# Moving the expert-key lookup of the PEER selection from the vector engine to GpSimd, with rotating match buffers and a shorter early phase

A Trainium2 kernel in raw Bass, reviewed for correctness before it was run.

## The reference

~~~python
import math
import jax
import jax.numpy as jnp
from jax import lax
import numpy as np
D_MODEL = 1024
BATCH = 1
SEQ = 512
DEPTH = 1
ATTN_HEADS = 8
HEAD_DIM = 64
ATTN_WIDTH = ATTN_HEADS * HEAD_DIM
MOBA_BLOCK = 256
MOBA_TOPK = 3
MOBA_QCHUNK = 128
REL_BUCKETS = 32
REL_MAX_DISTANCE = 2048
GMLP_WIDTH = D_MODEL // 2
GMLP_GROUPS = 8
GMLP_GROUP_DIM = GMLP_WIDTH // GMLP_GROUPS
GMLP_CHUNK = 128
PEER_HEADS = 8
PEER_NKEYS = 128
PEER_EXPERTS = PEER_NKEYS * PEER_NKEYS
PEER_QDIM = 128
PEER_HALF = PEER_QDIM // 2
PEER_TOPK = 16
PEER_TOKCHUNK = 128
IN_WIDTH = 3 * ATTN_WIDTH + 2 * GMLP_WIDTH + 2 * D_MODEL
NORM_EPS = 1e-6
NEG_INF = -1e30
kernel_name = "hybrid_moba_gmlp_peer_block"
def rms_norm(x, g):
    xf = x.astype(jnp.float32)
    y = xf * lax.rsqrt(jnp.mean(xf * xf, axis=-1, keepdims=True) + NORM_EPS)
    return (y * g.astype(jnp.float32)).astype(x.dtype)
def layer_norm(x, g, b):
    xf = x.astype(jnp.float32)
    mu = jnp.mean(xf, axis=-1, keepdims=True)
    xc = xf - mu
    var = jnp.mean(xc * xc, axis=-1, keepdims=True)
    y = xc * lax.rsqrt(var + NORM_EPS) * g.astype(jnp.float32) + b.astype(jnp.float32)
    return y.astype(x.dtype)
def t5_bucket(rel):
    max_exact = REL_BUCKETS // 2
    n = jnp.maximum(rel, 0)
    nf = jnp.maximum(n, max_exact).astype(jnp.float32)
    large = max_exact + (jnp.log(nf / max_exact) / math.log(REL_MAX_DISTANCE / max_exact)
                         * (REL_BUCKETS - max_exact)).astype(jnp.int32)
    large = jnp.minimum(large, REL_BUCKETS - 1)
    return jnp.where(n < max_exact, n, large)
def moba_attention(q, k, v, rel_bias):
    B, S, H, dh = q.shape
    nb = -(-S // MOBA_BLOCK)
    pad = nb * MOBA_BLOCK - S
    q = q.transpose(0, 2, 1, 3)
    k = jnp.pad(k.transpose(0, 2, 1, 3), ((0, 0), (0, 0), (0, pad), (0, 0)))
    v = jnp.pad(v.transpose(0, 2, 1, 3), ((0, 0), (0, 0), (0, pad), (0, 0)))
    kb = k.reshape(B, H, nb, MOBA_BLOCK, dh)
    vb = v.reshape(B, H, nb, MOBA_BLOCK, dh)
    scale = dh ** -0.5
    q_blk = jnp.arange(S) // MOBA_BLOCK
    n_slots = min(MOBA_TOPK, nb - 1)
    if n_slots > 0:
        k_mean = jnp.mean(kb.astype(jnp.float32), axis=3)
        score = jnp.einsum('bhsd,bhnd->bhsn', q.astype(jnp.float32), k_mean)
        fully_past = jnp.arange(nb)[None, :] < q_blk[:, None]
        score = jnp.where(fully_past, score, NEG_INF)
        _, sel = lax.top_k(score, n_slots)
    else:
        sel = jnp.zeros((B, H, S, 0), jnp.int32)
    sel_valid = jnp.arange(n_slots)[None, :] < q_blk[:, None]
    nc = S // MOBA_QCHUNK
    q_c = q.reshape(B, H, nc, MOBA_QCHUNK, dh).transpose(2, 0, 1, 3, 4)
    sel_c = sel.reshape(B, H, nc, MOBA_QCHUNK, n_slots).transpose(2, 0, 1, 3, 4)
    valid_c = sel_valid.reshape(nc, MOBA_QCHUNK, n_slots)
    rb = rel_bias.T.astype(jnp.float32)
    b_ix = jnp.arange(B)[:, None, None]
    h_ix = jnp.arange(H)[None, :, None]
    offs = jnp.arange(MOBA_BLOCK)
    def one_chunk(args):
        qc, selc, validc, ci = args
        q_pos = ci * MOBA_QCHUNK + jnp.arange(MOBA_QCHUNK)
        own = (ci * MOBA_QCHUNK) // MOBA_BLOCK
        k_own = lax.dynamic_index_in_dim(kb, own, axis=2, keepdims=False)
        v_own = lax.dynamic_index_in_dim(vb, own, axis=2, keepdims=False)
        rel = q_pos[:, None] - (own * MOBA_BLOCK + offs)[None, :]
        lg = (jnp.einsum('bhqd,bhkd->bhqk', qc, k_own).astype(jnp.float32) * scale
              + rb[:, t5_bucket(rel)])
        logits = [jnp.where(rel >= 0, lg, NEG_INF)]
        for j in range(n_slots):
            idx = selc[..., j]
            k_j = kb[b_ix, h_ix, idx]
            rel_j = q_pos[:, None] - (idx[..., None] * MOBA_BLOCK + offs)
            lg = (jnp.einsum('bhqd,bhqkd->bhqk', qc, k_j).astype(jnp.float32) * scale
                  + rb[h_ix[..., None], t5_bucket(rel_j)])
            logits.append(jnp.where(validc[:, j][:, None], lg, NEG_INF))
        p = jax.nn.softmax(jnp.concatenate(logits, axis=-1), axis=-1).astype(vb.dtype)
        out = jnp.einsum('bhqk,bhkd->bhqd', p[..., :MOBA_BLOCK], v_own)
        for j in range(n_slots):
            v_j = vb[b_ix, h_ix, selc[..., j]]
            out = out + jnp.einsum('bhqk,bhqkd->bhqd',
                                   p[..., (j + 1) * MOBA_BLOCK:(j + 2) * MOBA_BLOCK], v_j)
        return out
    out = lax.map(one_chunk, (q_c, sel_c, valid_c, jnp.arange(nc)))
    return out.transpose(1, 0, 3, 2, 4).reshape(B, S, H * dh)
def spatial_gating(z_u, z_v, ln_g, ln_b, w_s, b_s):
    B, S, _ = z_u.shape
    u = jax.nn.gelu(z_u)
    v = layer_norm(jax.nn.gelu(z_v), ln_g, ln_b)
    nch = S // GMLP_CHUNK
    vc = v.reshape(B, nch, GMLP_CHUNK, GMLP_GROUPS, GMLP_GROUP_DIM)
    causal = jnp.tril(jnp.ones((GMLP_CHUNK, GMLP_CHUNK), dtype=bool))
    w = jnp.where(causal, w_s, jnp.zeros((), w_s.dtype)).astype(v.dtype)
    mixed = jnp.einsum('gts,bnsgc->bntgc', w, vc) + b_s.T[:, :, None].astype(v.dtype)
    return u * mixed.reshape(B, S, GMLP_WIDTH)
def token_mixing(h, w_in, gmlp_ln_g, gmlp_ln_b, gmlp_w_s, gmlp_b_s, rel_bias,
                 w_branch_attn, w_branch_gmlp, w_out):
    B, S, _ = h.shape
    proj = h @ w_in
    a3 = 3 * ATTN_WIDTH
    cuts = [ATTN_WIDTH, 2 * ATTN_WIDTH, a3, a3 + GMLP_WIDTH, a3 + 2 * GMLP_WIDTH,
            a3 + 2 * GMLP_WIDTH + D_MODEL]
    q, k, v, z_u, z_v, g_attn, g_gmlp = jnp.split(proj, cuts, axis=-1)
    heads = (B, S, ATTN_HEADS, HEAD_DIM)
    y_attn = moba_attention(q.reshape(heads), k.reshape(heads), v.reshape(heads), rel_bias)
    y_gmlp = spatial_gating(z_u, z_v, gmlp_ln_g, gmlp_ln_b, gmlp_w_s, gmlp_b_s)
    merged = (jax.nn.sigmoid(g_attn) * (y_attn @ w_branch_attn)
              + jax.nn.sigmoid(g_gmlp) * (y_gmlp @ w_branch_gmlp))
    return merged @ w_out
def peer_ffn(h, w_query, sub_keys, expert_u, expert_v):
    B, S, D = h.shape
    T = B * S
    x = h.reshape(T, D)
    q = (x @ w_query).reshape(T, PEER_HEADS, 2, PEER_HALF).astype(jnp.float32)
    sk = sub_keys.astype(jnp.float32)
    s1 = jnp.einsum('thd,kd->thk', q[:, :, 0], sk[0])
    s2 = jnp.einsum('thd,kd->thk', q[:, :, 1], sk[1])
    v1, i1 = lax.top_k(s1, PEER_TOPK)
    v2, i2 = lax.top_k(s2, PEER_TOPK)
    cand = (v1[..., :, None] + v2[..., None, :]).reshape(T, PEER_HEADS, PEER_TOPK * PEER_TOPK)
    sc, flat = lax.top_k(cand, PEER_TOPK)
    e = (jnp.take_along_axis(i1, flat // PEER_TOPK, axis=-1) * PEER_NKEYS
         + jnp.take_along_axis(i2, flat % PEER_TOPK, axis=-1))
    g = jax.nn.softmax(sc, axis=-1).astype(h.dtype)
    nchunk = T // PEER_TOKCHUNK
    def one_chunk(args):
        xc, ec, gc = args
        u = expert_u[ec]
        a = jax.nn.gelu(jnp.einsum('cd,chkd->chk', xc, u))
        return jnp.einsum('chk,chkd->cd', gc * a, expert_v[ec])
    out = lax.map(one_chunk, (x.reshape(nchunk, PEER_TOKCHUNK, D),
                              e.reshape(nchunk, PEER_TOKCHUNK, PEER_HEADS, PEER_TOPK),
                              g.reshape(nchunk, PEER_TOKCHUNK, PEER_HEADS, PEER_TOPK)))
    return out.reshape(B, S, D)
def setup_inputs(seed: int = 0) -> dict:
    key = jax.random.key(seed)
    ks = jax.random.split(key, 24)
    f32 = jnp.float32
    L = DEPTH
    def nrm(k, shape, scale):
        return jax.random.normal(k, shape, f32) * scale
    return {
        "x": nrm(ks[0], (BATCH, SEQ, D_MODEL), 1.0),
        "c": nrm(ks[1], (BATCH, D_MODEL), 1.0),
        "ada_w": nrm(ks[2], (L, D_MODEL, 6 * D_MODEL), 0.5 * D_MODEL ** -0.5),
        "ada_b": nrm(ks[3], (L, 6 * D_MODEL), 0.02),
        "pre_g1": 1.0 + nrm(ks[4], (L, D_MODEL), 0.02),
        "post_g1": 1.0 + nrm(ks[5], (L, D_MODEL), 0.02),
        "w_in": nrm(ks[6], (L, D_MODEL, IN_WIDTH), D_MODEL ** -0.5),
        "gmlp_ln_g": 1.0 + nrm(ks[7], (L, GMLP_WIDTH), 0.02),
        "gmlp_ln_b": nrm(ks[8], (L, GMLP_WIDTH), 0.02),
        "gmlp_w_s": nrm(ks[9], (L, GMLP_GROUPS, GMLP_CHUNK, GMLP_CHUNK), GMLP_CHUNK ** -0.5),
        "gmlp_b_s": 1.0 + nrm(ks[10], (L, GMLP_GROUPS, GMLP_CHUNK), 0.02),
        "rel_bias": nrm(ks[11], (REL_BUCKETS, ATTN_HEADS), 0.5),
        "w_branch_attn": nrm(ks[12], (L, ATTN_WIDTH, D_MODEL), ATTN_WIDTH ** -0.5),
        "w_branch_gmlp": nrm(ks[13], (L, GMLP_WIDTH, D_MODEL), GMLP_WIDTH ** -0.5),
        "w_out": nrm(ks[14], (L, D_MODEL, D_MODEL), D_MODEL ** -0.5),
        "pre_g2": 1.0 + nrm(ks[15], (L, D_MODEL), 0.02),
        "post_g2": 1.0 + nrm(ks[16], (L, D_MODEL), 0.02),
        "peer_w_query": nrm(ks[17], (L, D_MODEL, PEER_HEADS * PEER_QDIM), D_MODEL ** -0.5),
        "peer_sub_keys": nrm(ks[18], (L, 2, PEER_NKEYS, PEER_HALF), PEER_HALF ** -0.5),
        "peer_u": nrm(ks[19], (L, PEER_EXPERTS, D_MODEL), D_MODEL ** -0.5),
        "peer_v": nrm(ks[20], (L, PEER_EXPERTS, D_MODEL), D_MODEL ** -0.5),
    }
def reference(x, c, ada_w, ada_b, pre_g1, post_g1, w_in, gmlp_ln_g, gmlp_ln_b,
              gmlp_w_s, gmlp_b_s, rel_bias, w_branch_attn, w_branch_gmlp, w_out,
              pre_g2, post_g2, peer_w_query, peer_sub_keys, peer_u, peer_v):
    cond = jax.nn.silu(c)
    for l in range(DEPTH):
        mod = cond @ ada_w[l] + ada_b[l]
        sh1, sc1, gt1, sh2, sc2, gt2 = jnp.split(mod[:, None, :], 6, axis=-1)
        h = rms_norm(x, pre_g1[l]) * (1.0 + sc1) + sh1
        y = token_mixing(h, w_in[l], gmlp_ln_g[l], gmlp_ln_b[l], gmlp_w_s[l], gmlp_b_s[l],
                         rel_bias, w_branch_attn[l], w_branch_gmlp[l], w_out[l])
        x = x + gt1 * rms_norm(y, post_g1[l])
        h = rms_norm(x, pre_g2[l]) * (1.0 + sc2) + sh2
        y = peer_ffn(h, peer_w_query[l], peer_sub_keys[l], peer_u[l], peer_v[l])
        x = x + gt2 * rms_norm(y, post_g2[l])
    return x
_drawn_inputs = setup_inputs
def setup_inputs(seed=0):
    import zlib
    import numpy as np
    out = dict(_drawn_inputs(seed))
    spreads = {}
    factors = {'gmlp_ln_g': 3.466, 'gmlp_ln_b': 3.648, 'gmlp_b_s': 2.87, 'post_g2': 8.0}
    for name, (base, spread) in spreads.items():
        noise = np.random.default_rng([zlib.crc32(name.encode()), seed]).standard_normal(out[name].shape)
        drawn = base * np.exp(spread * noise) if base else spread * noise
        out[name] = jnp.asarray(drawn.astype(out[name].dtype))
    for name, factor in factors.items():
        out[name] = (out[name] * factor).astype(out[name].dtype)
    return out
~~~

## The kernel before

This version passed the check below.

Parts that the change does not touch are left out, as marked.

~~~python
from contextlib import ExitStack
import math
import numpy as np
import concourse.bass as bass
from concourse import mybir
P = 128
D = 1024
S = 512
NT = S // P
KD = D // P
HALF = 512
H, DH = 8, 64
AW = H * DH
GW = D // 2
G, GD = 8, 64
BUCKETS, MAX_DIST = 32, 2048
PH, NK, QD = 8, 128, 128
TOPK = 16
EPS = 1e-6
NEG = -1e30
LOWEST = -3.0e38
F32 = mybir.dt.float32
F32R = mybir.dt.float32r
U32 = mybir.dt.uint32
ALU = mybir.AluOpType
ACT = mybir.ActivationFunctionType
AX = mybir.AxisListType.X
N_ADA, N_IN = 6 * D // HALF, (3 * AW + 2 * GW + 2 * D) // HALF
ADA_FIRST = 4
BLOCKS = [("ada", b) for b in range(ADA_FIRST)]
for _b in range(N_IN):
    BLOCKS += [("in", _b)] + [("ada", b) for b in (ADA_FIRST + 2 * _b, ADA_FIRST + 2 * _b + 1) if b < N_ADA]
BLOCKS += [(kind, b) for kind in ("branch", "out") for b in range(2)]
BLOCK_NO = {block: n for n, block in enumerate(BLOCKS)}
N_BLK = len(BLOCKS)
RING = 3
GRP = 4
DT = NT - 1
DS = DT * P
STEP = 4
N_STEP = NK // STEP
CORNER = 4
CANDS = CORNER * TOPK + (TOPK - CORNER) * CORNER
EARLY = 20
POOL_ROWS = 2
def bucket_onehot():
    n = (S - 1) - np.arange(2 * S)
    exact = BUCKETS // 2
    nf = np.maximum(n, exact).astype(np.float32)
    large = exact + (np.log(nf / np.float32(exact)) / np.float32(math.log(MAX_DIST / exact))
                     * np.float32(BUCKETS - exact)).astype(np.int32)
    b = np.where(n < exact, n, np.minimum(large, BUCKETS - 1))
    hot = (np.arange(BUCKETS)[:, None] == b[None, :]) & (n >= 0)[None, :]
    return np.concatenate([hot, (n < 0)[None, :]]).astype(np.float32)
GATE_BLK = 5
def gate_jobs(a, b):
    return [("in", GATE_BLK + n // 4, n % 4) for n in range(a, b)]
def gates_before(h):
    at = 4 + 2 * h if h < 4 else 8 + h
    return gate_jobs(at, at + 1)
def gates_behind(h):
    return gate_jobs(5 + 2 * h, 6 + 2 * h) if h < 4 else []
JOBS = {}
for _names in (
# ... lines 65 to 68 left out
    [job for kind, b in BLOCKS[ADA_FIRST:BLOCK_NO["in", GATE_BLK]] for job in
     ([("in", b, j) for j in range(4)] if kind == "in" else [("ada", b)])],
    gate_jobs(0, 2), [("mix", q) for q in range(4)], [("s", 0, i) for i in range(NT)],
    gate_jobs(2, 4), [("gT", t) for t in range(NT)],
# ... lines 73 to 85 left out
NORMS = [(0, t) for t in range(NT)] + [(1, 0), (1, 1), (2, 0), (2, 1), (1, 2), (1, 3), (2, 2), (2, 3)] \
    + [(3, t) for t in range(NT)]
NORM_NO = {norm: n + 1 for n, norm in enumerate(NORMS)}
def build(nc, x, c, ada_w, ada_b, rows_g, w_in, ln_gb, w_s, b_s, rel, w_branch, w_out, w_query, keys,
  u_exp, u_by_key, v_exp, hot, ident_in, anti_in, out):
    bias_dram = nc.dram_tensor("bias_scratch", [H, 2 * S], F32, kind="Internal").ap()
    ctx = ExitStack()
    with ctx:
        def sb(name, shape, dt=F32):
            return ctx.enter_context(nc.sbuf_tensor(name, shape, dt))
        def sem(name):
            return ctx.enter_context(nc.semaphore(name))
        base_byte = -(-nc.sbuf_base // 64) * 64
        def at(name, kb, shape, dt=F32):
            t = nc.alloc_sbuf_tensor_at(name, shape, dt, offset=base_byte + int(kb * 1024))
            return t[tuple(slice(None) for _ in shape)]
# ... lines 102 to 128 left out
        gg = at("gg", 191.5, [P, NT, D])
        flipped = at("flipped", 191.5, [P, H, S])
        h2_0 = at("h2_0", 20, [P, D])
        pqT = at("pqT", 24, [P, PH, P])
        acc0 = at("acc0", 28, [P, D])
        skb = at("skb", 32, [P, 2 * NK])
        junk2 = at("junk2", 87.5, [P, D])
        picks = [at(f"picks{t}", kb, [P, 3, P]) for t, kb in enumerate((175.5, 99.5, 101, 177))]
        h2T = at("h2T", 119.5, [P, KD, S])
        wq = at("wq", 135.5, [P, 2, KD, HALF])
        cands = at("cands", 167.5, [P, PH, CANDS])
        top = at("top", 171, [P, 2 * PH, TOPK])
        top_i = at("top_i", 172, [P, 2 * PH, TOPK], U32)
        best = at("best", 173, [P, PH, TOPK])
        shifted = at("shifted", 173.5, [P, 2, P])
        match = at("match", 28, [P, 4 * TOPK, TOPK])
        starts = at("starts", 102.5, [P, P])
        expd = [at(f"expd{e}", kb, [P, P]) for e, kb in enumerate((91.5, 103, 108.5, 109))]
        h2 = at("h2", 175.5, [P, NT, D])
        scores = at("scores", 191.5, [P, 2, PH, 2 * NK])
        early, late = (at(f"lists{e}", kb, [P, 1280]) for e, kb in enumerate((92, 103.5)))
        def places_of(t):
            m = early if t < 2 else late
            return (m[:, 0:384].bitcast(U32).rearrange("p (n h k) -> p n h k", n=3, h=PH),
                    m[:, 384:768].rearrange("p (n h k) -> p n (h k)", n=3, h=PH),
                    m[:, 768:1024].rearrange("p (a s) -> p a s", a=2),
                    m[:, 1024:1280].rearrange("p (n k) -> p n k", n=2 * PH))
        iota_f = small[:, 224:240]
        esum, einv = small[:, 240:248], small[:, 248:256]
        split_at = 183.5
        h2_hi = at("h2_hi", split_at, [P, KD, DS], F32R)
        h2_lo = at("h2_lo", split_at + 12, [P, KD, DS], F32R)
        picksT = at("picksT", 178.5, [P, 3, DS])
        idx0 = at("idx0", 183, [P, P], U32)
        gate0 = picks[0][:, 2, :]
        apart = at("apart", 32, [P, 4, P])
        hot1 = [at(f"hot1_{r}", kb, [P, 4, P]) for r, kb in enumerate((163.5, 165.5, 167.5, 169.5))]
        hot2 = [at(f"hot2_{r}", kb, [P, 4, P]) for r, kb in enumerate((24, 26, 171.5, 32))]
        lane_i = at("lane_i", 174.5, [P, P], mybir.dt.int32)
        lane = at("lane", 175, [P, P])
        staged = [at("staged0", 35.5, [P, NK, P]), at("staged1", 99.5, [P, NK, P])]
        u_raw = at("u_raw", 99.5, [P, STEP, KD, P])
        v_raw = at("v_raw", 115.5, [P, STEP, D])
# ... lines 172 to 187 left out
        def mod(row):
            return gate2[:, :] if row == 5 else mods5[:, row, :]
        def cols(a, n=1):
            return small[:, a:a + n]
        sumsq, ms, rstd = (lambda k, t: cols(4 * k + t)), (lambda k, t: cols(16 + 4 * k + t)), \
            (lambda k, t: cols(32 + 4 * k + t))
# ... lines 194 to 207 left out
        banks = [ctx.enter_context(nc.psum_tensor(f"bank{i}", [P, HALF], F32)) for i in range(8)]
# ... lines 209 to 225 left out
        def group(kind):
            return [j for j in JOBS if j[0] == kind]
        x_in = [sem(f"x_in{t}") for t in range(NT)]
        c_in, ada_b_in, gains_in, ident_landed, ln_in, ws_in, bs_in = (
            sem(n) for n in ("c_in", "ada_b_in", "gains_in", "ident_landed", "ln_in", "ws_in", "bs_in"))
        hot_in, rel_in, rel_mask, bias_out, bias_in, keys_in = (
            sem(n) for n in ("hot_in", "rel_in", "rel_mask", "bias_out", "bias_in", "keys_in"))
        blk_in = [sem(f"blk_in{r}") for r in range(RING)]
        cond_exp, cond_ready, sq_ready, rstd_ready, pool_const, pool_chain, dve_chain = (
            sem(n) for n in ("cond_exp", "cond_ready", "sq_ready", "rstd_ready", "pool_const", "pool_chain",
                             "dve_chain"))
        h_ready, v_var, v_rs, v_normed, ws_masked, yg_ready, max_ready, exp_ready, p_ready = (
            sem(n) for n in ("h_ready", "v_var", "v_rs", "v_normed", "ws_masked", "yg_ready", "max_ready",
                             "exp_ready", "p_ready"))
        merged, x_new, h2_ready, idx_ready = (sem(n) for n in ("merged", "x_new", "h2_ready", "idx_ready"))
        wq_in, expd_ready, h2_hi_done, h2_lo_done, picks_ready, hot1_act, hot2_pool, hots_dve, apart_done = (
            sem(n) for n in ("wq_in", "expd_ready", "h2_hi_done", "h2_lo_done", "picks_ready", "hot1_act",
                             "hot2_pool", "hots_dve", "apart_done"))
        w_full, w_staged, picks_copied = sem("w_full"), sem("w_staged"), sem("picks_copied")
        picked, merge_read, own_gelu_done, y_taken = (
            sem(n) for n in ("picked", "merge_read", "own_gelu_done", "y_taken"))
        w_stored = [sem(f"w_stored{i}") for i in range(2)]
        u_raw_in, v_raw_in, w_row_in = ([sem(f"{n}{q}") for q in range(STEP)]
                                        for n in ("u_raw_in", "v_raw_in", "w_row_in"))
        u_hi_done, u_lo_done, v_hi_done, v_lo_done, a_full, gel_done, gated_done, g_hi_done, g_lo_done, v_done = (
            sem(n) for n in ("u_hi_done", "u_lo_done", "v_hi_done", "v_lo_done", "a_full", "gel_done",
                             "gated_done", "g_hi_done", "g_lo_done", "v_done"))
        idx_u_set, idx_v_set, u_rows_in, v_rows_in, u_rows_used, v_rows_used, coef_tick, acc_tick = (
            sem(n) for n in ("idx_u_set", "idx_v_set", "u_rows_in", "v_rows_in", "u_rows_used", "v_rows_used",
                             "coef_tick", "acc_tick"))
        chunks_summed, mods_ready = sem("chunks_summed"), sem("mods_ready")
        out_ready, out_stored = sem("out_ready"), sem("out_stored")
        dve_tick, pool_passed, scores_read = sem("dve_tick"), sem("pool_passed"), sem("scores_read")
        w_dram = nc.dram_tensor("w_scratch", [P, NK, DS], F32, kind="Internal").ap()
        DS_GROUPS = P // 4
        v_rows_by = v_exp.rearrange("(i b) d -> b i d", b=NK)
        def turn(j, q):
            return j // STEP + 1
        class Blocks:
            def __init__(self, array, axis):
                self.array, self.axis = array, axis
            def __getitem__(self, b):
                at_b = slice(b, b + 1) if isinstance(b, int) else bass.ds(b, 1)
                if self.axis == 0:
                    return self.array[at_b].rearrange("o p n -> (o p) n")
                return self.array[:, at_b].rearrange("p o n -> p (o n)")
        u_blocks, v_blocks, w_rows = Blocks(u_by_key, 0), Blocks(v_rows_by, 0), Blocks(w_dram, 1)
        def blk(n):
            return ring[:, n % RING]
        def landed(eng, *block):
            n = BLOCK_NO[block]
            eng.wait_ge(blk_in[n % RING], 16 * (n // RING + 1))
            return blk(n)
        sources = {"ada": ada_w, "in": w_in, "branch": w_branch, "out": w_out}
        w_src = [sources[kind][:, b * HALF:(b + 1) * HALF].rearrange("(k p) n -> p k n", p=P) for kind, b in BLOCKS]
        def last_reader(n):
            kind, b = BLOCKS[n]
            return {"ada": ("ada", b), "in": ("in", b, 3), "branch": ("bg", NT - 1, b), "out": ("y", NT - 1, b)}[kind]
        block = ctx.enter_context(nc.Block())
        @block.sync
        def _(sp):
# ... lines 287 to 345 left out
            for t in range(NT):
                sp.wait_ge(out_ready, t + 1)
                sp.dma_start(out[0, t * P:(t + 1) * P, :], acc0 if t == 0 else y_out[:, t - 1])\
                    .then_inc(out_stored, 16)
            sp.wait_ge(out_stored, 16 * NT)
        @block.gpsimd
        def _(pool):
            chain = [0]
            def link(ins):
                chain[0] += 1
                ins.then_inc(pool_chain, 1)
                pool.wait_ge(pool_chain, chain[0])
            def norm(k, t):
                pool.wait_ge(sq_ready, NORM_NO[k, t])
                link(pool.tensor_scalar(ms(k, t), sumsq(k, t), 1.0 / D, EPS, ALU.mult, ALU.add))
                pool.tensor_tensor(rstd(k, t), ms(k, t), mhalf, ALU.pow).then_inc(rstd_ready, 1)
            pool.memset(rel_sb, NEG).then_inc(rel_mask, 1)
            link(pool.memset(mhalf, -0.5))
            link(pool.iota(iota_i, pattern=[[1, TOPK]], base=0, channel_multiplier=0))
            stored(pool, ("ext", 0), ("ext", 1))
            pool.dma_start(bias_dram, ext).then_inc(bias_out, 16)
            for t in range(NT):
                norm(0, t)
            pool.wait_ge(bias_out, 16)
            pool.dma_start(flipped, bass.AP(bias_dram.tensor, 0, [[1, P], [2 * S, H], [1, S]]))\
                .then_inc(bias_in, 16)
            pool.dma_start(ln_row, ln_gb.partition_broadcast(P)).then_inc(ln_in, 16)
            multiplied(pool, *group("ada"))
            pool.dma_start(wsT[:, :, :], w_s).then_inc(ws_in, 16)
            pool.wait_ge(ws_in, 16)
            pool.affine_select(out=wsT[:, :, :], in_=wsT[:, :, :], compare_op=ALU.is_ge, fill=0.0, base=0,
                               pattern=[[0, G], [1, P]], channel_multiplier=-1).then_inc(ws_masked, 1)
            for t in range(NT):
                pool.wait_ge(v_var, t + 1)
                link(pool.tensor_scalar(v_ms(t), mv(t)[:, 1:2], 1.0, EPS, ALU.mult, ALU.add))
                pool.tensor_tensor(v_rstd(t), v_ms(t), mhalf, ALU.pow).then_inc(v_rs, 1)
            multiplied(pool, *group("ba"))
            pool.dma_start(skb, keys).then_inc(keys_in, 16)
            for k, t in NORMS[NT:3 * NT]:
                norm(k, t)
            pool.memset(one, 1.0).then_inc(pool_const, 1)
            link(pool.iota(lane_i, pattern=[[1, P]], base=0, channel_multiplier=0))
            pool.tensor_copy(lane, lane_i).then_inc(pool_const, 1)
            def gather(table, rows, ix, signal):
                for s in range(GRP):
                    pool.indirect_dma_start(out=rows[:, s], out_offset=None, in_=table,
                                            in_offset=bass.IndirectOffsetOnAxis(ap=ix[:, s:s + 1], axis=0))\
                        .then_inc(signal, 16)
            def group_of(n):
                return idx0[:, n * GRP:(n + 1) * GRP] if isinstance(n, int) else idx0[:, bass.ds(n * GRP, GRP)]
            def gate_rows(n, g, r, token, some):
                slots = 2 if len(some) == 4 else 4
                if not isinstance(g, int) or g >= 2:
                    pool.wait_ge(w_full, g - (slots - 1))
                    pool.nop().then_inc(pool_passed, 1)
                if not isinstance(n, int) or n:
                    pool.wait_ge(hot2_pool, n)
                    pool.nop().then_inc(pool_passed, 1)
                four = slice(token, token + 4) if isinstance(token, int) else bass.ds(token, 4)
                pool.tensor_copy(four_picks, picksT[:, 1:3, four]).then_inc(picks_copied, 1)
                pool.wait_ge(picks_copied, n + 1)
                pool.nop().then_inc(pool_passed, 1)
                for j in some:
                    ins = pool.tensor_scalar(hot2[r][:, j], lane, four_picks[:, 0, j:j + 1], four_picks[:, 1, j:j + 1],
                                             ALU.is_equal, ALU.mult)
                ins.then_inc(hot2_pool, 1)
            pool.wait_ge(pool_const, 2)
            stored(pool, ("kT", 1))
            for g in range(2):
                gate_rows(g, g, g, 4 * g, range(4))
            with pool.Fori(1, EARLY // 2) as m:
                for r in range(2):
                    gate_rows(m * 2 + r, m * 2 + r, r, m * 8 + 4 * r, range(4))
            stored(pool, ("kT", 2), ("kT", 3))
            pool.wait_ge(hot1_act, EARLY)
            with pool.Fori(EARLY // 4, DT * DS_GROUPS // 4) as m:
                for e in range(2):
                    gate_rows(m * 2 + (EARLY // 2 + e), m * 4 + (2 * e + 1), 2 * e + 1, m * 16 + (8 * e + 4),
                              range(4 - POOL_ROWS, 4))
            multiplied(pool, *group("h2T"))
            pool.wait_ge(idx_ready, 1)
            pool.wait_ge(w_stored[0], 32)
            pool.wait_ge(w_stored[1], 32)
            pool.tensor_copy(idx_u, group_of(0)).then_inc(idx_u_set, 1)
            pool.wait_ge(idx_u_set, 1)
            gather(u_exp, u_rows, idx_u, u_rows_in)
            pool.tensor_copy(idx_v, group_of(0)).then_inc(idx_v_set, 1)
            pool.wait_ge(idx_v_set, 1)
            gather(v_exp, v_rows, idx_v, v_rows_in)
# ... lines 435 to 449 left out
            for t in range(NT):
                norm(3, t)
        @block.tensor
        def _(pe):
# ... lines 454 to 562 left out
            for t in range(NT):
                cut = slice(t * P, (t + 1) * P)
                pe.wait_ge(h2_ready, t + 1)
                for f in range(2):
                    rows = h2_0 if t == 0 else h2[:, t]
                    transposes(("h2T", t, f), [rows[:, (4 * f + k) * P:(4 * f + k + 1) * P] for k in range(4)])
                stored(pe, ("h2T", t, 0), ("h2T", t, 1))
                for f in range(2):
                    o = start("pq", t, f)
                    for j in range(4):
                        for k in range(KD):
                            last = pe.matmul(o[:, j * P:(j + 1) * P], wq[:, f, k, j * P:(j + 1) * P], h2T[:, k, cut],
                                             start=(k == 0), stop=(k == KD - 1))
                    full(last, "pq", t, f)
                stored(pe, ("pq", t, 0), ("pq", t, 1))
                for q in range(4):
                    o = start("sc", t, q)
                    for e in range(2):
                        last = pe.matmul(o[:, e * 256:(e + 1) * 256], pqT[:, 2 * q + e, :], skb,
                                         start=True, stop=True)
                    full(last, "sc", t, q)
                if t + 2 < NT:
                    mixer_out(t + 2)
            def picks_across(t):
                pe.wait_ge(picks_ready, t + 1)
                transposes(("kT", t), [picks[t][:, a, :] for a in range(3)])
            picks_across(1)
            stored(pe, *[j for j in JOBS if JOBS[j] >= JOBS["kT", 1] - 7 and j not in (("kT", 2), ("kT", 3))])
            def spread(g, place, share):
                r = place % 2
                if share is None:
                    pe.wait_ge(hot1_act, g + 1)
                    pe.wait_ge(hot2_pool, g + 1)
                else:
                    pe.wait_ge(hots_dve, g - (EARLY - 1))
                    if r == 1:
                        pe.wait_ge(hot2_pool, share + 1)
                if isinstance(g, int):
                    if g >= 2:
                        pe.wait_ge(w_staged, g - 1)
                else:
                    pe.wait_ge(w_staged, g - 1)
                for j in range(4):
# ... lines 606 to 608 left out
            for g in range(2):
                spread(g, g, None)
            with pe.Fori(1, EARLY // 2) as m:
                for r in range(2):
                    spread(m * 2 + r, r, None)
            pe.wait_ge(w_staged, EARLY)
            picks_across(2)
            picks_across(3)
            stored(pe, ("kT", 2), ("kT", 3))
            with pe.Fori(EARLY // 4, DT * DS_GROUPS // 4) as m:
                for q in range(4):
                    spread(m * 4 + q, q, m * 2 + (EARLY // 2 + q // 2))
            def first(j, r):
                pe.wait_ge(u_lo_done, j + 1)
                if not isinstance(j, int) or j >= 2:
                    pe.wait_ge(gel_done, j - 1)
                o = banks[6 + r][:, 0:DS]
# ... lines 626 to 657 left out
        def _(act):
            def quads(a, t, f):
                return a[:, 4 * f:4 * f + 4, t * P:(t + 1) * P]
            def four(o):
                return o[:, :].rearrange("p (k t) -> p k t", k=4)
            def squares(k, t, a, spare):
# ... lines 664 to 674 left out
            for t in range(NT):
                for f in range(2):
                    o = take(act, "hT", t, f)
                    act.activation(quads(hT, t, f), four(o), ACT.Copy).then_inc(free("hT", t, f), 1)
            for h in range(H):
                o = take(act, "bt", h)
# ... lines 681 to 709 left out
            for t in range(NT):
                o = take(act, "gT", t)
                act.activation(ygT[:, :, t * P:(t + 1) * P], four(o), ACT.Copy).then_inc(free("gT", t), 1)
            for h in range(H):
                if h + 1 < H:
# ... lines 715 to 728 left out
            for t in range(NT):
                for f in range(2):
                    if (t, f) == (0, 0):
                        multiplied(act, ("pv", H - 1))
                    o = take(act, "mT", t, f)
                    act.activation(quads(mT, t, f), four(o), ACT.Copy, scale=0.5).then_inc(free("mT", t, f), 1)
            def mixer_out(t):
                for f in range(2):
# ... lines 737 to 759 left out
            for t in range(NT):
                for f in range(2):
                    o = take(act, "h2T", t, f)
                    act.activation(quads(h2T, t, f), four(o), ACT.Copy).then_inc(free("h2T", t, f), 1)
                if t:
                    multiplied(act, *[("sc", t - 1, q) for q in range(4)])
                for f in range(2):
                    o = take(act, "pq", t, f)
                    act.activation(pqT[:, 4 * f:4 * f + 4, :], four(o), ACT.Copy).then_inc(free("pq", t, f), 1)
                if t >= 2:
                    act.wait_ge(scores_read, t - 1)
# ... lines 771 to 892 left out
        def _(dve):
            chain = [0]
            def link(ins):
                chain[0] += 1
                ins.then_inc(dve_chain, 1)
# ... lines 898 to 902 left out
            for k in range(KD):
                dve.tensor_copy(cond[:, k, :], scol[:, k:k + 1].to_broadcast([P, P])).then_inc(cond_ready, 1)
            dve.wait_ge(ada_b_in, 32)
            def plus_bias(b):
                o = take(dve, "ada", b)
                half = mod(b // 2)[:, (b % 2) * HALF:(b % 2 + 1) * HALF]
                dve.tensor_tensor(half, o[:, :], half, ALU.add).then_inc(free("ada", b), 1)
            def with_gain(row, gain, one):
                link(dve.scalar_tensor_tensor(mod(row), mod(row), one, gains[:, gain, :], ALU.add, ALU.mult))
# ... lines 912 to 917 left out
            for t in range(NT):
                dve.wait_ge(rstd_ready, t + 1)
                link(dve.scalar_tensor_tensor(nat[:, t, :], xr[:, t, :], rstd(0, t), mod(1),
                                              ALU.mult, ALU.mult))
                dve.tensor_tensor(nat[:, t, :], nat[:, t, :], mod(0), ALU.add).then_inc(h_ready, 1)
            for kind, b in BLOCKS[ADA_FIRST:BLOCK_NO["in", GATE_BLK]]:
                if kind == "ada":
# ... lines 925 to 946 left out
            for t in range(NT):
                dve.wait_ge(v_rs, t + 1)
                link(dve.tensor_scalar(zv[:, t, :], zv[:, t, :], mv(t)[:, 0:1], v_rstd(t), ALU.subtract, ALU.mult))
                link(dve.tensor_tensor(zv[:, t, :], zv[:, t, :], ln_row[:, 0, :], ALU.mult))
                dve.tensor_tensor(zv[:, t, :], zv[:, t, :], ln_row[:, 1, :], ALU.add).then_inc(v_normed, 1)
            dve.wait_ge(v_normed, NT)
            dve.wait_ge(bs_in, 16)
# ... lines 954 to 964 left out
            def biased(h):
                if h >= 2:
                    multiplied(dve, *[("pT", h - 2, i) for i in range(NT)])
                for i in range(NT):
# ... lines 969 to 972 left out
                    dve.nop().then_inc(free("s", h, i), 1)
                    dve.tensor_scalar(nmx(h, i), mx(h, i), -1.0, None, ALU.mult).then_inc(max_ready, 1)
            def normed(h):
                for i in range(NT):
                    dve.wait_ge(exp_ready, NT * h + i + 1)
                    link(dve.reciprocal(rinv(h, i), rsum(h, i)))
                    dve.tensor_scalar(prob(h, i), prob(h, i), rinv(h, i), None, ALU.mult).then_inc(p_ready, 1)
            stored(dve, *group("bt"))
            biased(0)
# ... lines 982 to 986 left out
            for t in range(NT):
                for f in range(2):
# ... lines 989 to 995 left out
                    stored(dve, ("ba", t, f), ("bg", t, f))
                    dve.tensor_tensor(ga[:, t, cut], ga[:, t, cut], gg[:, t, cut], ALU.add).then_inc(merged, 1)
            dve.nop().then_inc(merge_read, 1)
            def x_step(t):
                dve.wait_ge(rstd_ready, NORM_NO[1, t])
                dve.wait_ge(x_in[t], 32)
                link(dve.scalar_tensor_tensor(nat[:, t, :], nat[:, t, :], rstd(1, t), mod(2), ALU.mult, ALU.mult))
                dve.tensor_tensor(xr[:, t, :], xr[:, t, :], nat[:, t, :], ALU.add).then_inc(x_new, 1)
            def h2_step(t):
                rows = h2_0 if t == 0 else h2[:, t]
                dve.wait_ge(rstd_ready, NORM_NO[2, t])
                link(dve.scalar_tensor_tensor(rows, xr[:, t, :], rstd(2, t), mod(4), ALU.mult, ALU.mult))
                dve.tensor_tensor(rows, rows, mod(3), ALU.add).then_inc(h2_ready, 1)
            ticks = [0]
            def tick(ins):
                ticks[0] += 1
                ins.then_inc(dve_tick, 1)
            def settled():
                dve.wait_ge(dve_tick, ticks[0])
            def pick(t):
# ... lines 1016 to 1048 left out
                tick(ins)
                settled()
                for h in range(PH):
                    dve.max_index(place[:, 0, h, 0:8], best[:, h, 0:8], cands[:, h])
                    ins = dve.match_replace(cands[:, h], best[:, h, 0:8], cands[:, h], LOWEST)
                tick(ins)
                settled()
                for h in range(PH):
                    ins = dve.max(best[:, h, 8:16], cands[:, h])
                tick(ins)
                settled()
                if t >= 2:
                    dve.wait_ge(expd_ready, t - 1)
                tick(dve.tensor_tensor(shifted[:, t % 2].rearrange("p (h k) -> p h k", h=PH), best,
                                       best[:, :, 0:1].to_broadcast([P, PH, TOPK]), ALU.subtract))
                for h in range(PH):
                    ins = dve.max_index(place[:, 0, h, 8:16], best[:, h, 8:16], cands[:, h])
                tick(ins)
                settled()
                dve.nop().then_inc(picked, 1)
                for n, by in ((1, 4), (2, 2)):
                    ins = dve.tensor_single_scalar(place[:, n], place[:, 0], by, ALU.logical_shift_right)
                tick(ins)
                settled()
                tick(dve.tensor_copy(place_n, place))
                settled()
                i_of, j_of = pair[:, 0], pair[:, 1]
                tick(dve.scalar_tensor_tensor(i_of, place_n[:, 2], -float(TOPK - CORNER), place_n[:, 1],
                                              ALU.add, ALU.max))
                settled()
                tick(dve.tensor_scalar(starts, i_of, float(CORNER), float(CORNER * (TOPK - CORNER)),
                                       ALU.mult, ALU.add))
                settled()
                tick(dve.scalar_tensor_tensor(starts, i_of, float(TOPK), starts, ALU.mult, ALU.min))
                settled()
                tick(dve.tensor_tensor(j_of, place_n[:, 0], starts, ALU.subtract))
                settled()
                for a in range(2):
                    for half in range(2):
                        heads = slice(4 * half, 4 * half + 4)
                        rows = slice(4 * TOPK * half, 4 * TOPK * half + 4 * TOPK)
                        wide = [P, 4 * TOPK, TOPK]
                        tick(dve.tensor_tensor(match, iota_f.unsqueeze(1).to_broadcast(wide),
                                               pair[:, a, rows].unsqueeze(2).to_broadcast(wide), ALU.is_equal))
                        settled()
                        four = match.rearrange("p (h s) j -> p h s j", h=4)
                        tick(dve.tensor_tensor(four, four,
                                               top_f.rearrange("p (h a) j -> p h a j", a=2)[:, heads, a]
                                               .unsqueeze(2).to_broadcast([P, 4, TOPK, TOPK]), ALU.mult))
                        settled()
                        tick(dve.tensor_reduce(picks[t][:, a, rows], match, AX, ALU.add))
                        settled()
            def divide(t):
                dve.wait_ge(expd_ready, t + 1)
                heads = expd[t].rearrange("p (h k) -> p h k", h=PH)
                tick(dve.tensor_reduce(esum, heads, AX, ALU.add))
                settled()
                tick(dve.reciprocal(einv, esum))
                settled()
                dve.tensor_tensor(picks[t][:, 2, :].rearrange("p (h k) -> p h k", h=PH), heads,
                                  einv.unsqueeze(2).to_broadcast([P, PH, TOPK]), ALU.mult).then_inc(picks_ready, 1)
            x_step(0)
            x_step(1)
            h2_step(0)
            h2_step(1)
            multiplied(dve, *group("mT"))
            dve.wait_ge(h2_ready, 2)
            tick(dve.tensor_copy(iota_f, iota_i))
            pick(0)
            divide(0)
            for t in range(2, NT):
                x_step(t)
                h2_step(t)
                pick(t - 1)
                if t == 2:
                    divide(1)
            pick(NT - 1)
            divide(2)
            dve.wait_ge(h2_hi_done, 1)
            dve.tensor_tensor(h2_lo, h2T[:, :, P:S], h2_hi.bitcast(F32), ALU.subtract).then_inc(h2_lo_done, 1)
            divide(3)
            link(dve.memset(acc0, 0.0))
            dve.wait_ge(picks_ready, NT)
            dve.scalar_tensor_tensor(idx0, picks[0][:, 0, :], float(NK), picks[0][:, 1, :], ALU.mult, ALU.add)\
                .then_inc(idx_ready, 1)
            stored(dve, ("kT", 2), ("kT", 3))
            dve.wait_ge(pool_const, 2)
            with dve.Fori(EARLY // 4, DT * DS_GROUPS // 4) as m:
                for r in range(4):
                    dve.wait_ge(w_full, m * 4 + (r - 3))
                    dve.tensor_tensor(hot1[r], lane.unsqueeze(1).to_broadcast([P, 4, P]),
                                      picksT[:, 0, bass.ds(m * 16 + 4 * r, 4)].unsqueeze(2).to_broadcast([P, 4, P]),
                                      ALU.is_equal)
                    for j in range(4 if r % 2 == 0 else 4 - POOL_ROWS):
                        token = bass.ds(m * 16 + (4 * r + j), 1)
                        ins = dve.tensor_scalar(hot2[r][:, j], lane, picksT[:, 1, token], picksT[:, 2, token],
                                                ALU.is_equal, ALU.mult)
                    ins.then_inc(hots_dve, 1)
            def u_low(j, q):
# ... lines 1148 to 1156 left out
            def block_step(b, q):
                r = q % 2
                dve.wait_ge(gel_done, b + 1)
                dve.wait_ge(w_row_in[q], 16 * turn(b, q))
                dve.tensor_tensor(gated[:, r], gel[:, r], w_row[:, q], ALU.mult).then_inc(gated_done, 1)
                if not isinstance(b, int) or b + 2 < NK:
                    u_low(b + 2, (q + 2) % STEP)
                dve.wait_ge(g_hi_done, b + 1)
                dve.tensor_tensor(g_lo[:, r], gated[:, r], g_hi[:, r].bitcast(F32), ALU.subtract)\
                    .then_inc(g_lo_done, 1)
                if not isinstance(b, int) or b + 1 < NK:
                    v_low(b + 1, (q + 1) % STEP)
            def own(n, q):
# ... lines 1170 to 1178 left out
                if q == 2:
                    dve.wait_ge(own_gelu_done, n + 1)
                    dve.wait_ge(v_rows_in, n * (16 * GRP) + 16 * GRP)
                    gates = gate0[:, n * GRP:(n + 1) * GRP] if isinstance(n, int) else gate0[:, bass.ds(n * GRP, GRP)]
                    dve.tensor_tensor(coef, dots_gelu, gates, ALU.mult).then_inc(coef_tick, 1)
                    dve.wait_ge(coef_tick, n + 1)
                for s in (2 * q - 4, 2 * q - 3):
# ... lines 1186 to 1206 left out
            for t in range(NT):
                rows = acc0 if t == 0 else y_out[:, t - 1]
                dve.wait_ge(rstd_ready, NORM_NO[3, t])
                link(dve.scalar_tensor_tensor(rows, rows, rstd(3, t), gate2, ALU.mult, ALU.mult))
                dve.tensor_tensor(rows, xr[:, t, :], rows, ALU.add).then_inc(out_ready, 1)
def kernel(x, c, ada_w, ada_b, pre_g1, post_g1, w_in, gmlp_ln_g, gmlp_ln_b, gmlp_w_s, gmlp_b_s, rel_bias,
           w_branch_attn, w_branch_gmlp, w_out, pre_g2, post_g2, peer_w_query, peer_sub_keys, peer_u, peer_v):
# ... lines 1214 to 1234 left out
    args = [nc.dram_tensor(k, list(v.shape), F32, kind="ExternalInput").ap() for k, v in arrays.items()]
    out = nc.dram_tensor("out", [1, S, D], F32, kind="ExternalOutput").ap()
# ... lines 1237 to 1239 left out
~~~

## The change

The lookup that turns chosen candidate positions into key numbers was a serial compare, multiply and reduce on the vector engine. The change leaves only the compare there (`matches`). GpSimd does the multiply and a halving tree of adds (`keys_of`), with three match buffers in rotation and the counters `matched` and `looked_up` between the engines. Divides, matches and picks are reordered so GpSimd works on one token tile while the vector engine picks the next, and `EARLY` drops to 12 so GpSimd reaches the last two tiles sooner.

~~~diff
--- before.py
+++ after.py
@@ -40,9 +40,9 @@
 STEP = 4
 N_STEP = NK // STEP
 CORNER = 4
 CANDS = CORNER * TOPK + (TOPK - CORNER) * CORNER
-EARLY = 20
+EARLY = 12
 POOL_ROWS = 2
 def bucket_onehot():
     n = (S - 1) - np.arange(2 * S)
     exact = BUCKETS // 2
@@ -140,9 +140,9 @@
         top = at("top", 171, [P, 2 * PH, TOPK])
         top_i = at("top_i", 172, [P, 2 * PH, TOPK], U32)
         best = at("best", 173, [P, PH, TOPK])
         shifted = at("shifted", 173.5, [P, 2, P])
-        match = at("match", 28, [P, 4 * TOPK, TOPK])
+        matchings = [at(f"match{n}", kb, [P, 4 * TOPK, TOPK]) for n, kb in enumerate((28, 35.5, 39.5, 110, 114))]
         starts = at("starts", 102.5, [P, P])
         expd = [at(f"expd{e}", kb, [P, P]) for e, kb in enumerate((91.5, 103, 108.5, 109))]
         h2 = at("h2", 175.5, [P, NT, D])
         scores = at("scores", 191.5, [P, 2, PH, 2 * NK])
@@ -152,8 +152,11 @@
             return (m[:, 0:384].bitcast(U32).rearrange("p (n h k) -> p n h k", n=3, h=PH),
                     m[:, 384:768].rearrange("p (n h k) -> p n (h k)", n=3, h=PH),
                     m[:, 768:1024].rearrange("p (a s) -> p a s", a=2),
                     m[:, 1024:1280].rearrange("p (n k) -> p n k", n=2 * PH))
+        def match_of(t, c):
+            r = (4 * t + c) % 3
+            return matchings[r] if t < 2 or r == 0 else matchings[r + 2]
         iota_f = small[:, 224:240]
         esum, einv = small[:, 240:248], small[:, 248:256]
         split_at = 183.5
         h2_hi = at("h2_hi", split_at, [P, KD, DS], F32R)
@@ -255,8 +258,9 @@
                              "coef_tick", "acc_tick"))
         chunks_summed, mods_ready = sem("chunks_summed"), sem("mods_ready")
         out_ready, out_stored = sem("out_ready"), sem("out_stored")
         dve_tick, pool_passed, scores_read = sem("dve_tick"), sem("pool_passed"), sem("scores_read")
+        matched, looked_up = sem("matched"), sem("looked_up")
         w_dram = nc.dram_tensor("w_scratch", [P, NK, DS], F32, kind="Internal").ap()
         DS_GROUPS = P // 4
         v_rows_by = v_exp.rearrange("(i b) d -> b i d", b=NK)
         def turn(j, q):
@@ -380,10 +384,27 @@
                 link(pool.tensor_scalar(v_ms(t), mv(t)[:, 1:2], 1.0, EPS, ALU.mult, ALU.add))
                 pool.tensor_tensor(v_rstd(t), v_ms(t), mhalf, ALU.pow).then_inc(v_rs, 1)
             multiplied(pool, *group("ba"))
             pool.dma_start(skb, keys).then_inc(keys_in, 16)
-            for k, t in NORMS[NT:3 * NT]:
+            def keys_of(t):
+                top_f = places_of(t)[3].rearrange("p (h a) j -> p h a j", a=2)
+                for c in range(4):
+                    heads = slice(4 * (c % 2), 4 * (c % 2) + 4)
+                    rows = slice(4 * TOPK * (c % 2), 4 * TOPK * (c % 2) + 4 * TOPK)
+                    m = match_of(t, c)
+                    four = m.rearrange("p (h s) j -> p h s j", h=4)
+                    pool.wait_ge(matched, 4 * t + c + 1)
+                    link(pool.tensor_tensor(four, four, top_f[:, heads, c // 2].unsqueeze(2)
+                                            .to_broadcast([P, 4, TOPK, TOPK]), ALU.mult))
+                    for w in (8, 4, 2):
+                        link(pool.tensor_tensor(m[:, :, 0:w], m[:, :, 0:w], m[:, :, w:2 * w], ALU.add))
+                    pool.tensor_tensor(picks[t][:, c // 2, rows], m[:, :, 0], m[:, :, 1], ALU.add)\
+                        .then_inc(looked_up, 1)
+            for k, t in NORMS[NT:3 * NT - 1]:
                 norm(k, t)
+            keys_of(0)
+            norm(*NORMS[3 * NT - 1])
+            keys_of(1)
             pool.memset(one, 1.0).then_inc(pool_const, 1)
             link(pool.iota(lane_i, pattern=[[1, P]], base=0, channel_multiplier=0))
             pool.tensor_copy(lane, lane_i).then_inc(pool_const, 1)
             def gather(table, rows, ix, signal):
@@ -415,8 +436,10 @@
                 gate_rows(g, g, g, 4 * g, range(4))
             with pool.Fori(1, EARLY // 2) as m:
                 for r in range(2):
                     gate_rows(m * 2 + r, m * 2 + r, r, m * 8 + 4 * r, range(4))
+            keys_of(2)
+            keys_of(3)
             stored(pool, ("kT", 2), ("kT", 3))
             pool.wait_ge(hot1_act, EARLY)
             with pool.Fori(EARLY // 4, DT * DS_GROUPS // 4) as m:
                 for e in range(2):
@@ -584,8 +607,9 @@
                 if t + 2 < NT:
                     mixer_out(t + 2)
             def picks_across(t):
                 pe.wait_ge(picks_ready, t + 1)
+                pe.wait_ge(looked_up, 4 * t + 4)
                 transposes(("kT", t), [picks[t][:, a, :] for a in range(3)])
             picks_across(1)
             stored(pe, *[j for j in JOBS if JOBS[j] >= JOBS["kT", 1] - 7 and j not in (("kT", 2), ("kT", 3))])
             def spread(g, place, share):
@@ -1082,23 +1106,19 @@
                 tick(dve.scalar_tensor_tensor(starts, i_of, float(TOPK), starts, ALU.mult, ALU.min))
                 settled()
                 tick(dve.tensor_tensor(j_of, place_n[:, 0], starts, ALU.subtract))
                 settled()
-                for a in range(2):
-                    for half in range(2):
-                        heads = slice(4 * half, 4 * half + 4)
-                        rows = slice(4 * TOPK * half, 4 * TOPK * half + 4 * TOPK)
-                        wide = [P, 4 * TOPK, TOPK]
-                        tick(dve.tensor_tensor(match, iota_f.unsqueeze(1).to_broadcast(wide),
-                                               pair[:, a, rows].unsqueeze(2).to_broadcast(wide), ALU.is_equal))
-                        settled()
-                        four = match.rearrange("p (h s) j -> p h s j", h=4)
-                        tick(dve.tensor_tensor(four, four,
-                                               top_f.rearrange("p (h a) j -> p h a j", a=2)[:, heads, a]
-                                               .unsqueeze(2).to_broadcast([P, 4, TOPK, TOPK]), ALU.mult))
-                        settled()
-                        tick(dve.tensor_reduce(picks[t][:, a, rows], match, AX, ALU.add))
-                        settled()
+            def matches(t):
+                pair = places_of(t)[2]
+                wide = [P, 4 * TOPK, TOPK]
+                for c in range(4):
+                    n = 4 * t + c
+                    if n >= 3:
+                        dve.wait_ge(looked_up, n - 2)
+                    rows = slice(4 * TOPK * (c % 2), 4 * TOPK * (c % 2) + 4 * TOPK)
+                    dve.tensor_tensor(match_of(t, c), iota_f.unsqueeze(1).to_broadcast(wide),
+                                      pair[:, c // 2, rows].unsqueeze(2).to_broadcast(wide), ALU.is_equal)\
+                        .then_inc(matched, 1)
             def divide(t):
                 dve.wait_ge(expd_ready, t + 1)
                 heads = expd[t].rearrange("p (h k) -> p h k", h=PH)
                 tick(dve.tensor_reduce(esum, heads, AX, ALU.add))
@@ -1114,22 +1134,24 @@
             multiplied(dve, *group("mT"))
             dve.wait_ge(h2_ready, 2)
             tick(dve.tensor_copy(iota_f, iota_i))
             pick(0)
-            divide(0)
             for t in range(2, NT):
                 x_step(t)
+                divide(t - 2)
                 h2_step(t)
+                matches(t - 2)
                 pick(t - 1)
-                if t == 2:
-                    divide(1)
+            matches(NT - 2)
             pick(NT - 1)
+            matches(NT - 1)
             divide(2)
             dve.wait_ge(h2_hi_done, 1)
             dve.tensor_tensor(h2_lo, h2T[:, :, P:S], h2_hi.bitcast(F32), ALU.subtract).then_inc(h2_lo_done, 1)
             divide(3)
             link(dve.memset(acc0, 0.0))
             dve.wait_ge(picks_ready, NT)
+            dve.wait_ge(looked_up, 4 * NT)
             dve.scalar_tensor_tensor(idx0, picks[0][:, 0, :], float(NK), picks[0][:, 1, :], ALU.mult, ALU.add)\
                 .then_inc(idx_ready, 1)
             stored(dve, ("kT", 2), ("kT", 3))
             dve.wait_ge(pool_const, 2)
~~~

## The check

The check is the build for the chip, then a run in the instruction-level simulator with its race detector on. The run must end, and the outputs must be finite and agree with the reference within bounds. The ways it can end:

A. it passes
B. a data race: two accesses to the same memory (SBUF, PSUM or DRAM) that nothing orders, a PSUM bank conflict among them
C. a semaphore race: a wait that different increments can meet, or an increment or clear that is not ordered with a wait and can change what the wait sees
D. deadlock or hang: instructions wait on each other for ever, whether the build finds the cycle, the simulator stops, or the run times out
E. NaN or inf turns up in an output or on the way
F. wrong values: finite, but they differ from the reference by more than the check allows
G. a read of memory that was never written or still holds another tile's data, or an access out of bounds
H. the build refuses the kernel: no space, an operand or instruction that the hardware rules do not allow, or a check of the builder such as low-precision accumulation
I. the chip stops the program with an error

## The review, before the run

**Match rotation.** DVE writes `match_of(t, c)` with slot n % 3, n = 4t + c. It first waits `looked_up >= n - 2`, so lookup n-3, the slot's previous user, is complete. GpSimd waits `matched >= n + 1`. Both counters reach 16, each has one producer engine, and the handover is sound.

**Placement.** Slots 1 and 2 for t < 2 occupy 35.5–43.5 KB, inside `staged0`. PE waits `looked_up >= 8` before the kT 1 transpose, and every write to `staged0` follows from that. For t >= 2 they occupy 110–118 KB, between `expd` (ends at 109.5) and `h2T` (119.5), inside `staged1`. The waits of `picks_across(2)` and `picks_across(3)` protect that use. `matches(0)` follows `h2_step(2)`, whose norm comes after norm (1,3), so the last mixer output is already done. Earlier owners of these bytes are in omitted lines.

**Slot 0 against `acc0`.** Slot 0 is `at("match0", 28, ...)`, 28–32 KB. `acc0` is `at("acc0", 28, [P, D])`, the same 4 KB. The last lookup is n = 15, and 15 % 3 = 0, so it uses slot 0.
- DVE's newest knowledge of GpSimd's lookups is `looked_up >= 13`, from `matches(3)`. It then runs `divide(2)`, the `h2_lo` subtract, `divide(3)` and `link(dve.memset(acc0, 0.0))`.
- `dve.wait_ge(looked_up, 4 * NT)` stands after that memset.
- `expd_ready` and `h2_hi_done` cannot carry the order. PE's kT 3 needs `picks_ready` 4 from `divide(3)`. GpSimd's work after `keys_of(3)` waits for kT 3.
- GpSimd may still have lookups 13, 14 and 15 to do. The memset can erase match 15 before its multiply, or GpSimd can write products into the cleared accumulator.

**`top_f` shared between tiles.** `places_of` returns `early` for t = 0 and 1, and `late` for t = 2 and 3. Previously DVE consumed `top_f` before leaving `pick(t)`. Now `keys_of(0)` reads `early[:, 1024:1280]` on GpSimd while DVE goes from `matches(0)` to `pick(1)`, which must refill the same `top_f`.
- DVE has waited only for `looked_up >= 1`, so the reads for c = 1, 2, 3 are unordered against that write.
- `pick` gains no wait in the change, and `looked_up` is new, so the omitted lines cannot wait on it.
- Tiles 2 and 3 repeat this: `matches(2)` waits at most `looked_up >= 9`, then `pick(3)` rewrites `late`.

The Trainium skill's "GPSIMD Engine Reference" gives about 4.5 µs for a 2048-element fp32 `tensor_tensor`. One lookup (1024 products and 960 adds) is therefore about 5 µs with overheads, and three are about 15 µs. The overlap is real. `pair` is shared too, but only DVE touches it.

**Deadlock.** `matches(2)` at n = 11 blocks until GpSimd finishes the early groups and lookup 8. Those need `divide(1)` and `looked_up` 8, both already supplied. It would hang only if ACT's exponential for tile 3 came before its early loop; that code is omitted, but such an order would defeat the early phase. `norm(2,3)` after `keys_of(0)` needs only `x_step(3)`, reached after `matches(0)` and `pick(1)`. `pool_const` moves later, but it already lay behind `divide(1)`.

**`EARLY` = 12.** Main loops start at m = 3, group 12. GpSimd's n starts at 12, and PE's waits on `hot2_pool` start at 13. `hots_dve` starts at 1. The remainder modulo 8 is the same as for 20.

**Instruction form and numerics.** The operands of the GpSimd multiply have three free dimensions in SBUF, as they had on DVE. A one-hot sum by tree is exact. `picks` parts 0 and 1 come from GpSimd and part 2 from DVE, on disjoint bytes; PE waits for both.

Least trusted: reuse of the 28 KB slot by `acc0`, and of `top_f` by the next pick. Both lack an ordering edge.

A 3%, B 89%, C 1%, D 3%, E 0.5%, F 2%, G 0.5%, H 0.8%, I 0.2%

Forecast: B

## The result

The version failed with a data race.

~~~text
RaceCondition: Single-core race (core 0)
WRITE(lists0_105) without proper synchronization with prior op READ(lists0_105) which is Pool instruction #50, but this WRITE is only synchronized with Pool instructions through #49.
Prior Instruction I-475 :  PL TensorTensor wait:S[matched]>=2 out=[dt.float32@match1_94_set:[[1024, 128], [1, 1024]]] in=[dt.float32@match1_94_set:[[1024, 128], [1, 1024]], dt.float32@lists0_105_set+1152:[[1280, 128], [32, 4], [0, 16], [1, 16]]] op=AluOpType.mult  update:S[pool_chain]++1
Current Instruction I-4950 : DVE TensorCopy out=[dt.float32@lists0_105_set+1024:[[1280, 128], [1, 256]]] in=[dt.uint32@top_i_90_set:[[256, 128], [1, 256]]] 
~~~

## The repair

A later version passed the same check. Against the failing version:

~~~diff
--- before.py
+++ after.py
@@ -141,24 +141,25 @@
         top_i = at("top_i", 172, [P, 2 * PH, TOPK], U32)
         best = at("best", 173, [P, PH, TOPK])
         shifted = at("shifted", 173.5, [P, 2, P])
         matchings = [at(f"match{n}", kb, [P, 4 * TOPK, TOPK]) for n, kb in enumerate((28, 35.5, 39.5, 110, 114))]
         starts = at("starts", 102.5, [P, P])
         expd = [at(f"expd{e}", kb, [P, P]) for e, kb in enumerate((91.5, 103, 108.5, 109))]
         h2 = at("h2", 175.5, [P, NT, D])
         scores = at("scores", 191.5, [P, 2, PH, 2 * NK])
         early, late = (at(f"lists{e}", kb, [P, 1280]) for e, kb in enumerate((92, 103.5)))
+        names = [at(f"names{e}", kb, [P, 2 * PH * TOPK]) for e, kb in enumerate((97, 118))]
         def places_of(t):
             m = early if t < 2 else late
             return (m[:, 0:384].bitcast(U32).rearrange("p (n h k) -> p n h k", n=3, h=PH),
                     m[:, 384:768].rearrange("p (n h k) -> p n (h k)", n=3, h=PH),
                     m[:, 768:1024].rearrange("p (a s) -> p a s", a=2),
-                    m[:, 1024:1280].rearrange("p (n k) -> p n k", n=2 * PH))
+                    (m[:, 1024:1280] if t % 2 == 0 else names[t // 2]).rearrange("p (n k) -> p n k", n=2 * PH))
         def match_of(t, c):
             r = (4 * t + c) % 3
             return matchings[r] if t < 2 or r == 0 else matchings[r + 2]
         iota_f = small[:, 224:240]
         esum, einv = small[:, 240:248], small[:, 248:256]
         split_at = 183.5
         h2_hi = at("h2_hi", split_at, [P, KD, DS], F32R)
         h2_lo = at("h2_lo", split_at + 12, [P, KD, DS], F32R)
         picksT = at("picksT", 178.5, [P, 3, DS])
@@ -1142,21 +1143,21 @@
                 matches(t - 2)
                 pick(t - 1)
             matches(NT - 2)
             pick(NT - 1)
             matches(NT - 1)
             divide(2)
             dve.wait_ge(h2_hi_done, 1)
             dve.tensor_tensor(h2_lo, h2T[:, :, P:S], h2_hi.bitcast(F32), ALU.subtract).then_inc(h2_lo_done, 1)
             divide(3)
-            link(dve.memset(acc0, 0.0))
             dve.wait_ge(picks_ready, NT)
             dve.wait_ge(looked_up, 4 * NT)
+            link(dve.memset(acc0, 0.0))
             dve.scalar_tensor_tensor(idx0, picks[0][:, 0, :], float(NK), picks[0][:, 1, :], ALU.mult, ALU.add)\
                 .then_inc(idx_ready, 1)
             stored(dve, ("kT", 2), ("kT", 3))
             dve.wait_ge(pool_const, 2)
             with dve.Fori(EARLY // 4, DT * DS_GROUPS // 4) as m:
                 for r in range(4):
                     dve.wait_ge(w_full, m * 4 + (r - 3))
                     dve.tensor_tensor(hot1[r], lane.unsqueeze(1).to_broadcast([P, 4, P]),
                                       picksT[:, 0, bass.ds(m * 16 + 4 * r, 4)].unsqueeze(2).to_broadcast([P, 4, P]),
~~~

## Which parts matter

Each of these was run through the same check:

- only the part of the repair at lines 150 to 150 (from `def places_of(t):`) of the failing version: failed with a data race, as before
- only the part of the repair at lines 1151 to 1154 (from `link(dve.memset(acc0, 0.0))`) of the failing version: failed with a data race, as before
- the repair without its part at lines 155 to 155 (from `m[:, 1024:1280].rearrange("p (n k) -> p n k", n=2 * PH))`) of the failing version: failed with a data race, as before
- the repair without its part at lines 1151 to 1154 (from `link(dve.memset(acc0, 0.0))`) of the failing version: failed with a data race ("RaceCondition: Single-core race (core 0) / READ(match0_93) without proper synchronization with prior op WRITE(acc0_79) which is DVE instruction #943, but this READ is only synchronized with DVE instructions through #935. / Prior Instruction I-5397 : DVE Memset out=[dt.float32@acc0_79_set:[[1024, 128], [1, 1024]]] mode=Const constant=0  update:S[dve_chain]++1")

## Why

**The fault.** `top_f` of a tile is the view `m[:, 1024:1280]` returned by `places_of`, and `m = early if t < 2 else late`. Tiles 0 and 1 therefore share one set of key names, and tiles 2 and 3 share another. Before the change this was safe, because DVE both wrote `top_f` and consumed it inside `pick(t)`, with a `settled()` wait behind each multiply that read it. After it, GpSimd reads `top_f` in `keys_of(0)`, while DVE goes from `matches(0)` straight to `pick(1)`, which refills the same bytes; `keys_of(2)`, `matches(2)` and `pick(3)` stand in the same relation. No wait was added for this new reader.

**The message, counted out.**
- The prior read waits `S[matched]>=2` and reads `lists0_105_set+1152` with a head step of 32. With n + 1 = 2, this is n = 1, so t = 0 and c = 1. Heads 4 to 7 start at 1024 + 4 × 32 = 1152, and slot 1 % 3 is `match1`. It is the multiply of lookup 1.
- The write is a `TensorCopy` from `top_i` to `lists0` at 1024, 256 wide. It refills `top_f` for tile 1 in `pick(1)`.
- DVE's last wait in `matches(0)` is at n = 3: `looked_up >= 1`. That count comes from the final add of lookup 0. A lookup is five GpSimd instructions: the multiply, three adds and the final add. The final add of lookup 0 is therefore #49 and the next multiply is #50, which matches "only synchronized with Pool instructions through #49".
- Lookups 2 and 3 lack an edge for the same reason. Tile 2 against `pick(3)` has the same pattern: at n = 11 DVE waits only `looked_up >= 9`. No run reports that pair.

**A second, independent fault.** `match0` and `acc0` both lie at 28 KB. `link(dve.memset(acc0, 0.0))` stands before `dve.wait_ge(looked_up, 4 * NT)`. Lookup 15 uses slot 0. The run without that part of the repair shows it: the memset is DVE #943, and the reader is synchronized through #935. Counting from the last compare of `matches(3)` as #935, `divide(2)` takes three instructions, the `h2_lo` subtract one, `divide(3)` three, and the memset is the eighth, #943.

**What removes them.** Lines 150 and 155 work together: `names` gives tiles 1 and 3 their own key names, so `pick(1)` and `pick(3)` no longer write bytes that GpSimd may still read.
- The definition alone changes nothing, and that run fails as before.
- Without line 155 the run also fails as before.
- With both but without the move of the memset, the first race is gone and the `acc0` race appears.

Moving the memset behind `looked_up` 16 puts it after the last lookup. Alone it leaves the first failure in place.

Both parts are cures. One removes the reuse of storage and the other adds the missing order. The `picks_ready` wait that the memset also moves behind is not what protects slot 0, since it is raised by DVE itself.

`EARLY`, the match rotation and the `matched` count are unchanged in the passing version, so none of them had to change for it to pass.

**Not settled.** No run separates `names0` from `names1`, so the race on `late` rests on the code. No run shows whether wrong values would have resulted.

## On a chip

Possibly: the architecture page of the Trainium skill says that engines run independently and synchronize only through semaphores, so DVE could replace tile 0's key names before GpSimd multiplies by them and so give wrong expert numbers. The `acc0` memset could likewise erase a match buffer, or be overwritten by products. Whether the timing on a chip would let either happen is not shown by any run.

## The review in hindsight

The forecast was right. The deciding step was to ask who reads `top_f` after the move and what DVE had waited for: "DVE has waited only for `looked_up >= 1`, so the reads for c = 1, 2, 3 are unordered against that write." The tool reports exactly the first of those reads, c = 1. The other named place, slot 0 under `acc0`, is confirmed by the run that leaves out the memset's move. The bound `looked_up >= 13` from `matches(3)` rests on the code, since that message counts DVE instructions and not lookups.

One weakness is that the review did not say which of the two would come first. It treated `acc0` before `top_f`, although `pick(1)` stands far earlier in DVE's code than the memset. It also called the overlap real from GpSimd's time alone, without the DVE time before the `top_f` copy; the missing edge was sufficient for the race without that estimate.

## What to carry to other kernels

When a consumer moves to another engine, list every input it reads, not only the buffer that is handed over, and ask what now orders the next write of each. A rotation counter with several slots lets the producer run ahead: here a wait for lookup n-3 released the match buffer but left up to three lookups still reading `top_f`. Where two names are allocated at the same address, check that the wait for the last user of one stands before the first write of the other, not after it. Each race report here names one pair, so look for others of the same kind before running again.
